# The fused q/k/v projection of the last token tile: sample rows stored as a high/low pair in one stationary operand, with the related scratch buffers and semaphores

A Trainium2 kernel in raw Bass, reviewed for correctness before it was run.

## The reference

~~~python
import math, functools
import jax, jax.numpy as jnp
from jax import lax
import numpy as np
D_MODEL = 1024
BATCH = 1
SEQ = 1024
DEPTH = 1
DEC_BATCH = 1
DEC_SEQ = 64
PAST_LEN = 2048
CHUNK = 64
QBLOCK = 128
N_HEADS = 8
HEAD_DIM = 64
ATTN_W = N_HEADS * HEAD_DIM
CONV_CH = 512
CONV_W = 31
D_FF = 2816
FFN_CONV_W = 3
N_IN = 3 * ATTN_W + 2 * CONV_CH + 2 * D_MODEL
SPLITS = (ATTN_W, 2 * ATTN_W, 3 * ATTN_W, 3 * ATTN_W + CONV_CH,
          3 * ATTN_W + 2 * CONV_CH, 3 * ATTN_W + 2 * CONV_CH + D_MODEL)
EPS = 1e-6
kernel_name = "hybrid_stickbreak_conformer_convffn_stream_step"
def rmsnorm(x, g):
    xf = x.astype(jnp.float32)
    y = xf * lax.rsqrt(jnp.mean(xf * xf, axis=-1, keepdims=True) + EPS)
    return (y * g.astype(jnp.float32)).astype(x.dtype)
def layernorm(x, g, b):
    xf = x.astype(jnp.float32)
    mu = jnp.mean(xf, axis=-1, keepdims=True)
    xc = xf - mu
    y = xc * lax.rsqrt(jnp.mean(xc * xc, axis=-1, keepdims=True) + EPS)
    return (y * g.astype(jnp.float32) + b.astype(jnp.float32)).astype(x.dtype)
def causal_dwconv(x, buf, w, b):
    width, ch = w.shape
    xp = jnp.concatenate([buf.astype(x.dtype), x], axis=1)
    y = lax.conv_general_dilated(xp, w[:, None, :].astype(x.dtype), window_strides=(1,),
                                 padding='VALID', dimension_numbers=('NWC', 'WIO', 'NWC'),
                                 feature_group_count=ch)
    return y + b, xp[:, -(width - 1):]
def sb_attend(q, k, v, q_pos, k_pos):
    z = jnp.einsum('bqhd,bkhd->bhqk', q.astype(jnp.float32), k.astype(jnp.float32)) * (HEAD_DIM ** -0.5)
    mask = k_pos[None, :] < q_pos[:, None]
    log_one_minus = jnp.where(mask, jax.nn.log_sigmoid(-z), 0.0)
    between = lax.cumsum(log_one_minus, axis=3, reverse=True) - log_one_minus
    weights = jnp.where(mask, jnp.exp(jax.nn.log_sigmoid(z) + between), 0.0)
    return jnp.einsum('bhqk,bkhd->bqhd', weights, v.astype(jnp.float32))
def sb_prompt(q, k, v):
    b, s, h, d = q.shape
    nb = s // QBLOCK
    qb = q.reshape(b, nb, QBLOCK, h, d).transpose(1, 0, 2, 3, 4)
    qpos = jnp.arange(s).reshape(nb, QBLOCK)
    kpos = jnp.arange(s)
    out = lax.map(lambda a: sb_attend(a[0], k, v, a[1], kpos), (qb, qpos))
    return out.transpose(1, 0, 2, 3, 4).reshape(b, s, h, d)
def sb_sample(q, k, v, k_past, v_past):
    p = k_past.shape[1]
    t = q.shape[1]
    k_all = jnp.concatenate([k_past.astype(k.dtype), k], axis=1)
    v_all = jnp.concatenate([v_past.astype(v.dtype), v], axis=1)
    return sb_attend(q, k_all, v_all, p + jnp.arange(t), jnp.arange(p + t))
def layer(x, conv_buf, ffn_buf, attend, norm1_g, w_in, b_in, q_norm_g, k_norm_g, w_attn_out,
          dw_w, dw_b, cn_g, cn_b, w_conv_out, b_conv_out, w_out, norm2_g, w_up,
          ffn_dw_w, ffn_dw_b, w_down):
    b, t, _ = x.shape
    h = rmsnorm(x, norm1_g)
    proj = h @ w_in + b_in
    q, k, v, glu_a, glu_b, g_attn, g_conv = jnp.split(proj, SPLITS, axis=-1)
    q = rmsnorm(q.reshape(b, t, N_HEADS, HEAD_DIM), q_norm_g)
    k = rmsnorm(k.reshape(b, t, N_HEADS, HEAD_DIM), k_norm_g)
    v = v.reshape(b, t, N_HEADS, HEAD_DIM)
    a = attend(q, k, v).astype(x.dtype).reshape(b, t, ATTN_W) @ w_attn_out
    u = glu_a * jax.nn.sigmoid(glu_b)
    c, new_conv = causal_dwconv(u, conv_buf, dw_w, dw_b)
    c = jax.nn.silu(layernorm(c, cn_g, cn_b)) @ w_conv_out + b_conv_out
    x = x + (jax.nn.sigmoid(g_attn) * a + jax.nn.sigmoid(g_conv) * c) @ w_out
    up, new_ffn = causal_dwconv(rmsnorm(x, norm2_g) @ w_up, ffn_buf, ffn_dw_w, ffn_dw_b)
    gate, val = jnp.split(up, 2, axis=-1)
    x = x + (jax.nn.silu(gate) * val) @ w_down
    return x, k, v, new_conv, new_ffn
def setup_inputs(seed: int = 0) -> dict:
    key = jax.random.key(seed)
    ks = jax.random.split(key, 32)
    f32 = jnp.float32
    nrm = lambda k, shape, s: jax.random.normal(k, shape, f32) * s
    gain = lambda k, shape: 1.0 + 0.02 * jax.random.normal(k, shape, f32)
    return {
        "x_prompt": nrm(ks[0], (BATCH, SEQ, D_MODEL), 1.0),
        "x_sample": nrm(ks[1], (DEC_BATCH, DEC_SEQ, D_MODEL), 1.0),
        "cache_sb_k": nrm(ks[2], (DEPTH, DEC_BATCH, PAST_LEN, N_HEADS, HEAD_DIM), 1.0),
        "cache_sb_v": nrm(ks[3], (DEPTH, DEC_BATCH, PAST_LEN, N_HEADS, HEAD_DIM), 1.0),
        "state_conv": nrm(ks[4], (DEPTH, DEC_BATCH, CONV_W - 1, CONV_CH), 0.5),
        "state_ffn_conv": nrm(ks[5], (DEPTH, DEC_BATCH, FFN_CONV_W - 1, 2 * D_FF), 1.0),
        "norm1_g": gain(ks[6], (DEPTH, D_MODEL)),
        "w_in": nrm(ks[7], (DEPTH, D_MODEL, N_IN), D_MODEL ** -0.5),
        "b_in": nrm(ks[8], (DEPTH, N_IN), 0.02),
        "q_norm_g": gain(ks[9], (DEPTH, HEAD_DIM)),
        "k_norm_g": gain(ks[10], (DEPTH, HEAD_DIM)),
        "w_attn_out": nrm(ks[11], (DEPTH, ATTN_W, D_MODEL), ATTN_W ** -0.5),
        "dw_w": nrm(ks[12], (DEPTH, CONV_W, CONV_CH), CONV_W ** -0.5),
        "dw_b": nrm(ks[13], (DEPTH, CONV_CH), 0.02),
        "cn_g": gain(ks[14], (DEPTH, CONV_CH)),
        "cn_b": nrm(ks[15], (DEPTH, CONV_CH), 0.02),
        "w_conv_out": nrm(ks[16], (DEPTH, CONV_CH, D_MODEL), CONV_CH ** -0.5),
        "b_conv_out": nrm(ks[17], (DEPTH, D_MODEL), 0.02),
        "w_out": nrm(ks[18], (DEPTH, D_MODEL, D_MODEL), D_MODEL ** -0.5),
        "norm2_g": gain(ks[19], (DEPTH, D_MODEL)),
        "w_up": nrm(ks[20], (DEPTH, D_MODEL, 2 * D_FF), D_MODEL ** -0.5),
        "ffn_dw_w": nrm(ks[21], (DEPTH, FFN_CONV_W, 2 * D_FF), FFN_CONV_W ** -0.5),
        "ffn_dw_b": nrm(ks[22], (DEPTH, 2 * D_FF), 0.02),
        "w_down": nrm(ks[23], (DEPTH, D_FF, D_MODEL), D_FF ** -0.5),
        "final_g": gain(ks[24], (D_MODEL,)),
    }
def reference(x_prompt, x_sample, cache_sb_k, cache_sb_v, state_conv, state_ffn_conv,
              norm1_g, w_in, b_in, q_norm_g, k_norm_g, w_attn_out, dw_w, dw_b, cn_g, cn_b,
              w_conv_out, b_conv_out, w_out, norm2_g, w_up, ffn_dw_w, ffn_dw_b, w_down, final_g):
    bp = x_prompt.shape[0]
    conv_zero = jnp.zeros((bp, CONV_W - 1, CONV_CH), x_prompt.dtype)
    ffn_zero = jnp.zeros((bp, FFN_CONV_W - 1, 2 * D_FF), x_prompt.dtype)
    xp, xs = x_prompt, x_sample
    kp, vp, ks_, vs_, cp, cs, fp, fs = [], [], [], [], [], [], [], []
    for l in range(DEPTH):
        w = (norm1_g[l], w_in[l], b_in[l], q_norm_g[l], k_norm_g[l], w_attn_out[l],
             dw_w[l], dw_b[l], cn_g[l], cn_b[l], w_conv_out[l], b_conv_out[l], w_out[l],
             norm2_g[l], w_up[l], ffn_dw_w[l], ffn_dw_b[l], w_down[l])
        xp, k1, v1, c1, f1 = layer(xp, conv_zero, ffn_zero, sb_prompt, *w)
        attend_s = functools.partial(sb_sample, k_past=cache_sb_k[l], v_past=cache_sb_v[l])
        xs, k2, v2, c2, f2 = layer(xs, state_conv[l], state_ffn_conv[l], attend_s, *w)
        kp.append(k1); vp.append(v1); cp.append(c1); fp.append(f1)
        ks_.append(k2); vs_.append(v2); cs.append(c2); fs.append(f2)
    y_prompt = rmsnorm(xp, final_g)
    y_sample = rmsnorm(xs, final_g)
    return (y_prompt, y_sample, jnp.stack(kp), jnp.stack(vp), jnp.stack(ks_), jnp.stack(vs_),
            jnp.stack(cp), jnp.stack(cs), jnp.stack(fp), jnp.stack(fs))
_drawn_inputs = setup_inputs
def setup_inputs(seed=0):
    import zlib
    import numpy as np
    out = dict(_drawn_inputs(seed))
    spreads = {}
    factors = {'q_norm_g': 53.983,
     'dw_b': 4.344,
     'cn_g': 7.491,
     'cn_b': 8.0,
     'b_conv_out': 5.238,
     'norm2_g': 2.804,
     'ffn_dw_b': 4.219,
     'final_g': 8.13}
    for name, (base, spread) in spreads.items():
        noise = np.random.default_rng([zlib.crc32(name.encode()), seed]).standard_normal(out[name].shape)
        drawn = base * np.exp(spread * noise) if base else spread * noise
        out[name] = __import__('jax').numpy.asarray(drawn.astype(out[name].dtype))
    for name, factor in factors.items():
        out[name] = (out[name] * factor).astype(out[name].dtype)
    return out
~~~

## The kernel before

This version passed the check below.

Parts that the change does not touch are left out, as marked.

~~~python
from contextlib import ExitStack
import concourse.bass as bass
from concourse import mybir
from concourse.bass import ds
F32 = mybir.dt.float32
F32R = mybir.dt.float32r
BF16 = mybir.dt.bfloat16
ALU = mybir.AluOpType
ACT = mybir.ActivationFunctionType
AX_X = mybir.AxisListType.X
P = 128
D = 1024
SEQ, DEC, PAST = 1024, 64, 2048
T = SEQ + DEC
H, DH = 8, 64
AW = H * DH
CC, CW = 512, 31
FF, FW = 2816, 3
KT = D // P
NT = (T + P - 1) // P
PAIRS = H // 2
TOK = [P * t for t in range(NT - 1)] + [T - P]
CHUNKS = [(0, 364), (364, 728), (728, T)]
EPS = 1e-6
QB = 64
NB = T // QB
UCOLS = CW - 1 + T + CW - 1
U_SAMPLE = CW - 1 + SEQ
COUT = SEQ + CW - 1 + DEC
NSLOT = 5
# ... lines 31 to 43 left out
UNITS = attention_units()
NU = len(UNITS)
ROUNDS = [tuple(range(u, min(u + 2, NU))) for u in range(0, NU, 2)]
NR = len(ROUNDS) + 2
PASTS = [u for u, x in enumerate(UNITS) if x[6] is not None]
# ... lines 49 to 52 left out
WT_JOBS = ["k0", "k1", "k2", "q0", "q1", "q2"]
for _r in range(NR):
    WT_JOBS += [f"w{u}" for u in units_of(_r - 2)] + [f"past{j}" for j in pasts_of(_r + 1)]
NWT = len(WT_JOBS)
def build(nc, a, o, scr):
    ctx = ExitStack()
    with ctx:
        def sb(name, shape, dt=F32, c=ctx):
            return c.enter_context(nc.sbuf_tensor(name, shape, dt))
        def sem(name):
            return ctx.enter_context(nc.semaphore(name))
        bank = [ctx.enter_context(nc.psum_tensor(f"bank{i}", [P, 512], F32)) for i in range(8)]
        ident = sb("ident", [P, P])
        identb = sb("identb", [P, P], BF16)
        maskb = sb("maskb", [P, 2, P], BF16)
        prm = sb("prm", [P, 88])
        dww = sb("dww", [P, 4, CW])
        ffw = sb("ffw", [P, FW, 44])
        epst = sb("epst", [P, 1])
        conv_state = sb("conv_state", [P, 4, CW - 1])
        ffn_state = sb("ffn_state", [P, 2, 44])
        PRM_BIN, PRM_DWB, PRM_CNG, PRM_CNB, PRM_BCO, PRM_FDB = 0, 24, 28, 32, 36, 44
        utail = sb("utail", [P, 4, 2 * (CW - 1)])
        wraw = sb("wraw", [P, 2, KT * P])
        whi = sb("whi", [P, NSLOT, KT * P], F32R)
        wlo = sb("wlo", [P, NSLOT, KT * P], F32R)
        hctx = ctx.enter_context(ExitStack())
        hhi = sb("hhi", [P, KT, T], F32R, hctx)
        hlo = sb("hlo", [P, KT, T], F32R, hctx)
        w_in = a["w_in"][0].rearrange("(k p) n -> p k n", p=P)
        def gate_col(g):
            return 3 * AW + 2 * CC + D * (g % 2) + P * (g // 2)
        def gate_bias(g):
            at = PRM_BIN + 8 + KT * (g % 2) + g // 2
            return prm[:, at:at + 1]
        def later(n, least=1):
            return not isinstance(n, int) or n >= least
        def split_passes(x_hi, x_lo, y_hi, y_lo):
            return ((x_hi, y_hi), (x_hi, y_lo), (x_lo, y_hi))
        qctx = ctx.enter_context(ExitStack())
        stage = sb("stage", [P, NT, 3 * P], c=qctx)
        bqkv = sb("bqkv", [P, 3 * P], c=qctx)
        gqk = sb("gqk", [P, 2 * P], c=qctx)
        ssq = sb("ssq", [P, NT * 4], c=qctx)
        junk = sb("junk", [P, 4, DH], c=qctx)
        raw_in = [sem(f"raw_in{i}") for i in range(2)]
        hi_done, lo_done = sem("hi_done"), sem("lo_done")
        g_in2, b_in2 = sem("g_in2"), sem("b_in2")
        pj_ready, qkv_ev, stat_done = sem("pj_ready"), sem("qkv_ev"), sem("stat_done")
        b_ev, a_ev, kv_out, v_copy, wt_ready = sem("b_ev"), sem("a_ev"), sem("kv_out"), sem("v_copy"), sem("wt_ready")
        gate_ev, gate_out2, c_out, o_out = sem("gate_ev"), sem("gate_out2"), sem("c_out"), sem("o_out")
        PJ, XB = bank[0:2], bank[2:6]
        PREP_BEFORE_RAW = [0, -1, 1, 2, 3]
        RAW_USES = ((3, {0: 0, 2: 1, 4: 2}), (2, {1: 0, 3: 1}))
        def raw_count(s, p):
            if s % 2 == 0 and p == 0:
                return {0: 1, 4: 2}[s]
            per, at = RAW_USES[s % 2]
            return per * p + at[s] + s % 2
        def load_slot(sp, s, p, col):
            need = 1 if p == 0 and s == 4 else PREP_BEFORE_RAW[s] + 5 * p
            if later(need):
                sp.wait_ge(lo_done, need)
            sp.dma_start(wraw[:, s % 2, :].rearrange("p (k n) -> p k n", k=KT),
                         w_in[:, :, ds(col, P)]).then_inc(raw_in[s % 2], 16)
        def load_qkv(sp, s, p):
            load_slot(sp, s, p, AW * s + P * p)
        def load_ab(sp, x, p):
# ... lines 121 to 123 left out
                         a["b_in"][0, 0:3 * AW].rearrange("(x n) -> x n", x=3)[:, ds(P * p, P)]
                         .partition_broadcast(P)).then_inc(b_in2, 16)
        def slot_lo(eng, s, p):
            eng.wait_ge(hi_done, 5 * p + s + 1)
            eng.tensor_tensor(wlo[:, s, :], wraw[:, s % 2, :], whi[:, s, :].bitcast(F32),
                               ALU.subtract).then_inc(lo_done, 1)
        def slot_hi(act, s, p):
            act.wait_ge(raw_in[s % 2], 16 * raw_count(s, p))
            if isinstance(p, int) and p == 5:
                act.wait_ge(pj_ready, 15 * PAIRS + 3 * s + 3)
            elif later(p):
                act.wait_ge(pj_ready, 15 * p - 6 if s < 3 else 15 * p)
            act.activation(whi[:, s, :], wraw[:, s % 2, :], ACT.Copy).then_inc(hi_done, 1)
        def qkv_stats(act, p, t):
            act.wait_ge(qkv_ev, NT * p + t + 1)
            if t > 0 or later(p):
                act.wait_ge(stat_done, NT * p + t)
            for g in range(4):
                ins = act.activation(junk[:, g, :], stage[:, t, DH * g:DH * g + DH], ACT.Square,
                                     accum_out=ssq[:, 4 * t + g:4 * t + g + 1])
            ins.then_inc(stat_done, 1)
        def qkv_evac(dve, p, t):
            dve.wait_ge(pj_ready, 15 * p + t + 1)
            if t == 0:
                dve.wait_ge(b_in2, 16 * p + 16)
                if later(p):
                    dve.wait_ge(kv_out, 64 * p)
                    dve.wait_ge(v_copy, p)
                    dve.wait_ge(wt_ready, NWT * (p - 1) + 6)
            dve.tensor_tensor(stage[:, t, :], PJ[t % 2][:, 0:3 * P], bqkv[:, :], ALU.add).then_inc(qkv_ev, 1)
        def qkv_half(pe, p, t, half):
            if half == 0:
                if t == 0:
                    pe.wait_ge(lo_done, 5 * p + 3)
                if t >= 2:
                    pe.wait_ge(qkv_ev, NT * p + t - 1)
                elif later(p):
                    pe.wait_ge(a_ev, 3 * p)
                    pe.wait_ge(b_ev, 3 * p)
            tok = slice(TOK[t], TOK[t] + P)
            for k in range(4 * half, 4 * half + 4):
                ws = slice(P * k, P * k + P)
                for n, (x, w) in enumerate(split_passes(hhi, hlo, whi, wlo)):
                    mm = pe.matmul(PJ[t % 2][:, 0:3 * P], x[:, k, tok], w[:, 0:3, ws],
                                   start=(k == 0 and n == 0), stop=(k == KT - 1 and n == 2))
            if half:
                mm.then_inc(pj_ready, 1)
        with ExitStack() as c1:
            xt = sb("xt", [P, 3, D], c=c1)
            sq = sb("sq", [P, 2, D], c=c1)
            wraw2, raw2_in = sb("wraw2", [P, KT * P], c=c1), sem("raw2_in")
            g1 = sb("g1", [P, D], c=c1)
            ss = sb("ss1", [P, NT], c=c1)
            sd = sb("sd1", [P, NT + 1], c=c1)
            rs = sb("rs1", [P, NT], c=c1)
            prm_rows = sb("prm_rows", [88, P], c=c1)
            dww_rows = sb("dww_rows", [CW, CC], c=c1)
            ffw_rows = sb("ffw_rows", [44, FW, P], c=c1)
            fst_rows = sb("fst_rows", [44, 2, P], c=c1)
            cst_rows = sb("cst_rows", [CW - 1, CC], c=c1)
            x_in = [sem(f"x_in{i}") for i in range(3)]
            par_in, g_in = sem("par_in"), sem("g_in")
            const_done, maskf_done = sem("const_done"), sem("maskf_done")
            maskf = sb("maskf", [P, 2, P], c=c1)
            sq_done, sd_done, rs_done1 = sem("sq_done"), sem("sd_done"), sem("rs_done1")
            xn_done, xt_ready = sem("xn_done"), sem("xt_ready")
            h_hi_done, h_lo_done = sem("h_hi_done"), sem("h_lo_done")
            par_ready, par_done = sem("par_ready"), sem("par_done")
            block = c1.enter_context(nc.Block())
            @block.sync
            def _(sp):
                def load_x(t):
                    if t >= 3:
                        sp.wait_ge(xt_ready, t - 2)
                    if t < NT - 1:
                        sp.dma_start(xt[:, t % 3, :], a["x_prompt"][0, P * t:P * t + P, :]).then_inc(x_in[t % 3], 16)
                    else:
                        sp.dma_start(xt[0:64, t % 3, :], a["x_prompt"][0, SEQ - 64:SEQ, :]).then_inc(x_in[t % 3], 16)
                        sp.dma_start(xt[64:P, t % 3, :], a["x_sample"][0]).then_inc(x_in[t % 3], 16)
                load_x(0)
                sp.dma_start(g1[:, :], a["norm1_g"][0:1, :].to_broadcast([P, D])).then_inc(g_in, 16)
                load_qkv(sp, 0, 0)
                load_x(1)
                load_qkv(sp, 1, 0)
                sp.dma_start(wraw2[:, :].rearrange("p (k n) -> p k n", k=KT),
# ... lines 209 to 220 left out
                sp.dma_start(ffw_rows[:, :, :], a["ffn_dw_w"][0].rearrange("w (r c) -> r w c", c=P)).then_inc(par_in, 16)
                sp.dma_start(fst_rows[:, :, :], a["state_ffn_conv"][0, 0].rearrange("w (r c) -> r w c", c=P)).then_inc(par_in, 16)
                sp.dma_start(cst_rows[:, :], a["state_conv"][0, 0]).then_inc(par_in, 16)
                for t in range(4, NT):
                    load_x(t)
                    if t in (5, 6):
                        load_ab(sp, t - 5, 0)
                for x, name in enumerate(("q_norm_g", "k_norm_g")):
                    for hd in range(2):
                        sp.dma_start(gqk[:, P * x + DH * hd:P * x + DH * hd + DH],
                                     a[name][0:1, :].to_broadcast([P, DH])).then_inc(g_in2, 16)
                load_qkv(sp, 0, 1)
                load_qkv(sp, 1, 1)
            @block.gpsimd
            def _(pool):
                pool.memset(ident[:, :], 0.0).then_inc(maskf_done, 1)
                pool.memset(maskf[:, :, :], 0.0).then_inc(maskf_done, 1)
                pool.memset(epst[:, :], EPS).then_inc(maskf_done, 1)
                pool.wait_ge(maskf_done, 3)
                pool.affine_select(out=ident[:, :], in_=ident[:, :], compare_op=ALU.not_equal, fill=1.0, base=0,
                                   pattern=[[-1, P]], channel_multiplier=1).then_inc(maskf_done, 1)
                pool.wait_ge(maskf_done, 4)
                pool.affine_select(out=maskf[:, 0, :], in_=maskf[:, 0, :], compare_op=ALU.is_gt, fill=-1e30, base=0,
                                   pattern=[[-1, P]], channel_multiplier=1).then_inc(maskf_done, 1)
                for half in range(2):
                    rows = slice(64 * half, 64 * half + 64)
                    pool.wait_ge(maskf_done, 5 + half)
                    pool.affine_select(out=maskf[rows, 1, :], in_=maskf[rows, 1, :], compare_op=ALU.is_gt,
                                       fill=-1e30, base=64, pattern=[[-1, P]],
                                       channel_multiplier=1).then_inc(maskf_done, 1)
                pool.wait_ge(maskf_done, 7)
                pool.memset(maskf[:, 1, 0:64], -1e30).then_inc(maskf_done, 1)
            def hi_parts(act, t):
                for j in range(2):
                    act.wait_ge(xt_ready, t + 1)
                    new = 64 if t == NT - 1 else 0
                    act.activation(hhi[:, 4 * j:4 * j + 4, TOK[t] + new:TOK[t] + P],
                                   XB[2 * (t % 2) + j][:, :].rearrange("p (k t) -> p k t", k=4)[:, :, new:],
                                   ACT.Copy).then_inc(h_hi_done, 1)
            def third_hi(act):
                act.wait_ge(raw2_in, 16)
                act.activation(whi[:, 2, :], wraw2[:, :], ACT.Copy).then_inc(hi_done, 1)
            def third_lo(dve):
                dve.wait_ge(hi_done, 3)
                dve.tensor_tensor(wlo[:, 2, :], wraw2[:, :], whi[:, 2, :].bitcast(F32), ALU.subtract).then_inc(lo_done, 1)
            @block.scalar
            def _(act):
# ... lines 268 to 281 left out
                    if t >= 1:
                        hi_parts(act, t - 1)
                    if t == 1:
                        slot_hi(act, 1, 0)
                        third_hi(act)
                    if t in (4, 6):
                        slot_hi(act, 1 + t // 2, 0)
                    if t >= 5:
                        qkv_stats(act, 0, t - 5)
                hi_parts(act, NT - 1)
                for t in range(NT - 5, NT - 1):
                    qkv_stats(act, 0, t)
            @block.vector
            def _(dve):
                def lo_parts(t):
                    for j in range(2):
                        dve.wait_ge(h_hi_done, 2 * t + j + 1)
                        new = 64 if t == NT - 1 else 0
                        dve.tensor_tensor(hlo[:, 4 * j:4 * j + 4, TOK[t] + new:TOK[t] + P],
                                          XB[2 * (t % 2) + j][:, :].rearrange("p (k t) -> p k t", k=4)[:, :, new:],
                                          hhi[:, 4 * j:4 * j + 4, TOK[t] + new:TOK[t] + P].bitcast(F32),
                                          ALU.subtract).then_inc(h_lo_done, 1)
                def parameters():
                    dve.wait_ge(maskf_done, 8)
                    dve.tensor_copy(identb[:, :], ident[:, :]).then_inc(const_done, 1)
                    dve.tensor_copy(maskb[:, :, :], maskf[:, :, :]).then_inc(const_done, 1)
                    dve.wait_ge(par_ready, 1)
                    b4, b5 = bank[6], bank[7]
                    dve.tensor_copy(prm[:, :], b4[:, 0:88]).then_inc(par_done, 1)
                    dve.tensor_copy(ffw[:, :, :], b4[:, 88:220].rearrange("p (w r) -> p w r", w=3)).then_inc(par_done, 1)
                    dve.tensor_copy(ffn_state[:, :, :], b4[:, 220:308].rearrange("p (w r) -> p w r", w=2)).then_inc(par_done, 1)
                    dve.tensor_copy(dww[:, :, :], b5[:, 0:128].rearrange("p (k w) -> p k w", k=4)[:, :, 0:CW]).then_inc(par_done, 1)
                    dve.tensor_copy(conv_state[:, :, :],
                                    b5[:, 128:256].rearrange("p (k w) -> p k w", k=4)[:, :, 0:CW - 1]).then_inc(par_done, 1)
                dve.wait_ge(g_in, 16)
                for t in range(NT):
                    dve.wait_ge(sd_done, t + 1)
# ... lines 319 to 337 left out
                    qkv_evac(dve, 0, t)
            @block.tensor
            def _(pe):
                def parameters():
                    pe.wait_ge(par_in, 160)
                    b4, b5 = bank[6], bank[7]
                    pe.transpose(b4[:, 0:88], prm_rows[:, :], ident[0:88, 0:88])
                    for w in range(FW):
                        pe.transpose(b4[:, 88 + 44 * w:132 + 44 * w], ffw_rows[:, w, :], ident[0:44, 0:44])
                    for w in range(2):
                        pe.transpose(b4[:, 220 + 44 * w:264 + 44 * w], fst_rows[:, w, :], ident[0:44, 0:44])
                    for k in range(4):
                        pe.transpose(b5[:, 32 * k:32 * k + CW], dww_rows[:, P * k:P * k + P], ident[0:CW, 0:CW])
                        mm = pe.transpose(b5[:, 128 + 32 * k:128 + 32 * k + CW - 1], cst_rows[:, P * k:P * k + P],
                                          ident[0:CW - 1, 0:CW - 1])
                    mm.then_inc(par_ready, 1)
                def qkv_job(t):
                    pe.wait_ge(h_lo_done, 2 * t + 2)
                    for half in range(2):
                        qkv_half(pe, 0, t, half)
                pe.wait_ge(maskf_done, 4)
                for t in range(NT):
                    pe.wait_ge(xn_done, t + 1)
                    if t >= 2:
                        pe.wait_ge(h_lo_done, 2 * (t - 1))
                    for k in range(KT):
                        mm = pe.transpose(XB[2 * (t % 2) + k // 4][:, (k % 4) * P:(k % 4 + 1) * P],
                                          xt[:, t % 3, k * P:(k + 1) * P], ident[:, :])
                    mm.then_inc(xt_ready, 1)
                    if t == 4:
                        parameters()
                    if t >= 1:
                        qkv_job(t - 1)
                qkv_job(NT - 1)
        with ExitStack() as c2:
            vnew = sb("vnew", [P, NT, P], c=c2)
            kT = sb("kT", [P, T], c=c2)
# ... lines 375 to 398 left out
            ZB, WB, OB = bank[2:4], bank[4:6], bank[6:8]
            AB_ROUND = {9: (0, 1), 10: (2,), 11: (3,), 12: (4,), 13: (5,), 14: (6,), 15: (7,), 16: (8, 9, 10, 11)}
            GATE_ROUND = {r: (2 * r, 2 * r + 1) if r < 13 else (13 + r,) for r in range(NR)}
            B_EVAC_ROUND, A_EVAC_ROUND = {10: 0, 14: 1}, {12: 0, 16: 1}
            NORM_ROUND = {11: 0, 12: 1, 13: 2}
            HI_ROUND, LO_ROUND = {9: 0, 10: 1, 13: 2}, {10: 0, 12: 1, 14: 2}
# ... lines 405 to 415 left out
            TAPS = dealt([[0, 0, 0, 0, 0, 0, 0, 0, 0, 0, 0, 0, 0, 0, 0, 0, 0],
# ... lines 417 to 426 left out
            def _(sp):
# ... lines 428 to 448 left out
                def store_kv(p):
                    sp.wait_ge(norm_done, 3 * p + 3)
                    for x, name in ((1, "k"), (2, "v")):
                        dst = o[f"{name}_prompt"][0, 0].rearrange("(t r) h d -> r t (h d)", r=P)
                        sp.dma_start(dst[:, :, ds(P * p, P)], stage[:, 0:NT - 1, P * x:P * x + P]).then_inc(kv_out, 16)
                        dst = o[f"{name}_sample"][0, 0].rearrange("t h d -> t (h d)")
                        sp.dma_start(dst[:, ds(P * p, P)], stage[64:P, NT - 1, P * x:P * x + P]).then_inc(kv_out, 16)
                def store_c(p):
                    sp.wait_ge(tap_done, CW * p + CW)
                    dst = scr["c"][ds(p, 1)].rearrange("a p t -> (a p) t")
                    sp.dma_start(dst[:, 0:SEQ], c_sb[:, 0:SEQ]).then_inc(c_out, 16)
                    sp.dma_start(dst[:, SEQ:T], c_sb[:, U_SAMPLE:COUT]).then_inc(c_out, 16)
                def store_o(p):
                    sp.wait_ge(o_ev, 3 * p + 3)
# ... lines 463 to 515 left out
            def _(act):
# ... lines 517 to 537 left out
                def roots(p):
                    act.wait_ge(stat_done, NT * p + NT)
                    act.activation(sdq[:, :], ssq[:, :], ACT.Sqrt, bias=epst[:, 0:1], scale=1.0 / DH).then_inc(sdq_done, 1)
                def copy_v(p):
                    act.wait_ge(qkv_ev, NT * p + NT)
                    if later(p):
                        act.wait_ge(av_done, NU * (p - 1) + PASTS[0])
                    act.activation(vnew[:, :, :], stage[:, :, 2 * P:3 * P], ACT.Copy).then_inc(v_copy, 1)
                def qk_evac(p, n):
                    act.wait_ge(wt_ready, NWT * p + n + 1)
# ... lines 548 to 554 left out
                    else:
                        t0, b0, n_ = (512 * j, 0, 512) if j < 2 else (SEQ, P - DEC, DEC)
                        ins = act.activation((kT if n < 3 else qT)[:, t0:t0 + n_], b[:, b0:b0 + n_], ACT.Copy)
                    ins.then_inc(act_ev, 1)
                def sig(p, s):
                    n = UNITS[s][3]
# ... lines 561 to 568 left out
                    act.activation(sn[:, s % 2, 512 - n:512], z, ACT.Sigmoid, scale=-DH ** -0.5)
                    act.activation(sg[:, s % 4, 0:n], z, ACT.Sigmoid, scale=DH ** -0.5).then_inc(sig_done, 1)
                def w_evac(p, s):
                    n = UNITS[s][3]
# ... lines 573 to 583 left out
                def o_evac(p, g):
# ... lines 585 to 591 left out
                    for hd in range(2):
                        r = slice(DH * hd, DH * hd + DH)
                        ins = act.activation(o_sb[r, SEQ:T], OB[0][r, QB * hd:QB * hd + QB], ACT.Copy)
                    ins.then_inc(o_ev, 1)
                def gate_evac(n):
                    g, c = n // 3, n % 3
# ... lines 598 to 670 left out
            def _(dve):
# ... lines 672 to 676 left out
                def a_evac(p, c):
# ... lines 678 to 685 left out
                    for x0, x1 in parts:
                        at = x0 + (CW - 1 if x0 < SEQ else 2 * (CW - 1))
                        ins = dve.scalar_tensor_tensor(
                            out=u[:, ds(p % 2, 1), at:at + x1 - x0].rearrange("p a t -> p (a t)"),
                            in0=PJ[(10 + 2 * c) % 2][:, x0 - c0:x1 - c0], scalar=bias, in1=sigb[:, x0 - c0:x1 - c0],
                            op0=ALU.add, op1=ALU.mult)
                    ins.then_inc(a_ev, 1)
                def tap(p, k):
                    if k == 0:
# ... lines 695 to 700 left out
                    if k == 0:
                        dve.tensor_scalar(c_sb[:, :], x, w, prm[:, ds(PRM_DWB + p, 1)], ALU.mult, ALU.add).then_inc(tap_done, 1)
                    else:
                        dve.wait_ge(tap_done, CW * p + k)
                        dve.scalar_tensor_tensor(out=c_sb[:, :], in0=x, scalar=w, in1=c_sb[:, :], op0=ALU.mult,
                                                 op1=ALU.add).then_inc(tap_done, 1)
                def norm(p, third):
                    if third == 0:
# ... lines 709 to 712 left out
                        dve.wait_ge(rsq_done, p + 1)
                        dve.wait_ge(qkv_ev, NT * p + NT)
                        if isinstance(p, int) and p == 0:
                            dve.wait_ge(g_in2, 64)
                    t0 = 3 * third
                    x = stage[:, t0:t0 + 3, 0:2 * P].rearrange("p t (g d) -> p t g d", d=DH)
                    dve.tensor_tensor(x, x, rsq[:, 4 * t0:4 * t0 + 12].rearrange("p (t g) -> p t g", g=4).unsqueeze(3)
                                      .to_broadcast([P, 3, 4, DH]), ALU.mult).then_inc(m1_done, 1)
                    dve.wait_ge(m1_done, 3 * p + third + 1)
                    y = stage[:, t0:t0 + 3, 0:2 * P]
# ... lines 723 to 779 left out
            def _(pe):
# ... lines 781 to 785 left out
                def ab_half(p, n, half):
                    if half == 0:
                        if n == 0:
                            pe.wait_ge(lo_done, 5 * p + 5)
                        if n < 2:
                            pe.wait_ge(qkv_ev, NT * p + 8 + n)
                        elif n % 2 == 0:
                            pe.wait_ge(b_ev, 3 * p + n // 2)
# ... lines 794 to 977 left out
        O_AT = (2, 3, 0, 1)
# ... lines 979 to 981 left out
        NG = 2 * KT
        FIRST_FFN = [(0, 0), (1, 1), (2, 2), (3, 3)]
# ... lines 984 to 1012 left out
        def make_lo(eng, sems, n, parity, dst, hi):
            eng.wait_ge(sems[1], n + 1)
            eng.tensor_tensor(dst, wraw[:, parity, :], hi.bitcast(F32), ALU.subtract).then_inc(sems[2], 1)
        with ExitStack() as c3:
            chi, clo = pinned("chi", 0), pinned("clo", 1)
# ... lines 1018 to 1066 left out
            def _(pool):
                pool.memset(ones[:, :], 1.0 / CC).then_inc(ones_done, 1)
                def c_lo(c):
                    c0, c1_ = CHUNKS[c]
                    pool.wait_ge(chi_done, c + 1)
                    pool.tensor_tensor(clo[:, :, c0:c1_], craw[:, :, c0:c1_], chi[:, :, c0:c1_].bitcast(F32),
                                       ALU.subtract).then_inc(clo_done, 1)
                pool.wait_ge(lo_done, 29)
                slot_lo(pool, 4, 5)
# ... lines 1076 to 1080 left out
            def _(act):
# ... lines 1082 to 1089 left out
                def squares(c):
                    c0, c1_ = CHUNKS[c]
                    act.wait_ge(xc_done, c + 1)
                    if c:
                        act.wait_ge(var_ready, c)
                    act.activation(csq[:, :, 0:c1_ - c0], craw[:, :, c0:c1_], ACT.Square).then_inc(csq_done, 1)
                def roots():
                    for c, (c0, c1_) in enumerate(CHUNKS):
# ... lines 1098 to 1100 left out
                def sigmoids(c):
# ... lines 1102 to 1107 left out
                    for m in range(4):
                        ins = act.activation(csig[:, m, 0:c1_ - c0], craw[:, m, c0:c1_], ACT.Sigmoid,
                                             scale=prm[:, PRM_CNG + m:PRM_CNG + m + 1],
                                             bias=prm[:, PRM_CNB + m:PRM_CNB + m + 1])
                    ins.then_inc(csig_done, 1)
                def c_hi(c):
                    c0, c1_ = CHUNKS[c]
# ... lines 1115 to 1141 left out
            def _(dve):
                def sum_channels(c, src, out, half_done, done):
                    n = CHUNKS[c][1] - CHUNKS[c][0]
                    dve.tensor_tensor(csq[:, 0:2, 0:n], src[:, 0:2], src[:, 2:4], ALU.add).then_inc(half_done, 1)
                    dve.wait_ge(half_done, c + 1)
                    dve.tensor_tensor(out, csq[:, 0, 0:n], csq[:, 1, 0:n], ALU.add).then_inc(done, 1)
                dve.wait_ge(c_in, 64)
                for c, (c0, c1_) in enumerate(CHUNKS):
# ... lines 1150 to 1152 left out
                for c, (c0, c1_) in enumerate(CHUNKS):
                    dve.wait_ge(mean_ready, c + 1)
                    x = craw[:, :, c0:c1_]
                    dve.tensor_tensor(x, x, bank[4 + c][:, 0:c1_ - c0].unsqueeze(1).to_broadcast([P, 4, c1_ - c0]),
                                      ALU.subtract).then_inc(xc_done, 1)
                for c, (c0, c1_) in enumerate(CHUNKS):
                    dve.wait_ge(csq_done, c + 1)
# ... lines 1160 to 1167 left out
                for c, (c0, c1_) in enumerate(CHUNKS):
                    dve.wait_ge(csig_done, c + 1)
                    dve.wait_ge(cn_done, c + 1)
                    for m in range(4):
                        ins = dve.tensor_scalar(craw[:, m, c0:c1_], craw[:, m, c0:c1_],
                                                prm[:, PRM_CNG + m:PRM_CNG + m + 1], prm[:, PRM_CNB + m:PRM_CNB + m + 1],
                                                ALU.mult, ALU.add)
                    ins.then_inc(caff_done, 1)
                    dve.wait_ge(caff_done, c + 1)
                    dve.tensor_tensor(craw[:, :, c0:c1_], craw[:, :, c0:c1_], csig[:, :, 0:c1_ - c0],
# ... lines 1178 to 1217 left out
        CH_OF_TOK = [next(c for c in range(3) if CHUNKS[c][1] >= t0 + P) for t0 in TOK]
        def sample_down_job(pe, d, w_slots, i, down_ev, down_ready, lo_sem, lo_need, joined, banks=(4, 5, 6, 7)):
# ... lines 1220 to 1230 left out
            mm.then_inc(down_ready, 1)
        def sample_down_add(dve, d, i, down_ready, down_ev, main_added, joined, banks=(4, 5, 6, 7)):
            half = d % 2
            b, y = bank[banks[d % len(banks)]], x1[0:DEC, NT - 1, 512 * half:512 * half + 512]
# ... lines 1235 to 1237 left out
            if joined:
                dve.tensor_tensor(y, b[0:DEC, :], y, ALU.add).then_inc(down_ev, 1)
                return
            dve.tensor_tensor(y, b[0:DEC, :], y, ALU.add).then_inc(main_added, 1)
            dve.wait_ge(main_added, 2 * i + half + 1)
            dve.tensor_tensor(y, b[DEC:P, :], y, ALU.add).then_inc(down_ev, 1)
        def down_job(pe, d, acts, w_slots, i, down_ev, down_ready, lo_sem, lo_need, w_sem, w_need, banks=(4, 5, 6, 7)):
            t, half = d // 2, d % 2
# ... lines 1246 to 1260 left out
        def down_add(dve, d, i, down_ready, down_ev, banks=(4, 5, 6, 7)):
# ... lines 1262 to 1265 left out
            y = x1[:, t, 512 * half:512 * half + 512]
            dve.tensor_tensor(y, bank[banks[d % len(banks)]][:, :], y, ALU.add).then_inc(down_ev, 1)
        w_out_slots = [(whi[:, 3 + k, :], wlo[:, 3 + k, :]) for k in range(2)]
        mlh = sb("mlh", [P, 2, 2 * T], F32R)
# ... lines 1270 to 1272 left out
        NI = KT // 2
        with ExitStack() as c4:
# ... lines 1275 to 1284 left out
            def _(sp):
# ... lines 1286 to 1294 left out
                def load_x1(part):
# ... lines 1296 to 1298 left out
                    if part == 2:
                        sp.dma_start(x1[0:DEC, NT - 1, :], a["x_sample"][0]).then_inc(x1_in, 16)
                def round_(i, last):
                    for j in range(2):
# ... lines 1303 to 1321 left out
            def _(pool):
                def round_(i, slots):
                    for j in range(2):
                        for c, (c0, c1_) in enumerate(CHUNKS):
# ... lines 1326 to 1329 left out
                            if end < c1_:
                                ins = pool.tensor_tensor(mlo_sample[:, j, :], mixa[:, (3 * j + c) % 2, end - c0:c1_ - c0],
                                                         mhi[:, j, SEQ:T].bitcast(F32), ALU.subtract)
                            ins.then_inc(m_lo_done, 1)
                    for k, slot in enumerate(slots):
                        make_lo(pool, raw4, 4 * i + k, k % 2, wlo[:, slot, :], whi[:, slot, :])
# ... lines 1336 to 1367 left out
            def _(dve):
                def mix(i, j, c):
# ... lines 1370 to 1377 left out
                    dve.scalar_tensor_tensor(out=mixc[:, x, 0:n], in0=bank[b % 4][:, 0:n],
                                             scalar=prm[:, ds(PRM_BCO + 2 * i + j, 1)], in1=gch[:, c, 1, 0:n],
                                             op0=ALU.add, op1=ALU.mult).then_inc(ac_ev, 1)
                    dve.wait_ge(ac_ready, 12 * i + b + 2)
                    dve.tensor_tensor(mixa[:, x, 0:n], bank[(b + 1) % 4][:, 0:n], gch[:, c, 0, 0:n],
                                      ALU.mult).then_inc(ac_ev, 1)
                    dve.wait_ge(ac_ev, 12 * i + b + 2)
                    dve.tensor_tensor(mixa[:, x, 0:n], mixa[:, x, 0:n], mixc[:, x, 0:n], ALU.add).then_inc(mix_done, 1)
                def round_(i):
                    for j in range(2):
# ... lines 1388 to 1394 left out
                for c, (c0, c1_) in enumerate(CHUNKS):
                    for m in (0, 2):
                        dve.wait_ge(o_hi_done, 2 * c + m // 2 + 1)
                        dve.tensor_tensor(olo[:, m:m + 2, c0:c1_], oraw[:, O_AT[m]:O_AT[m] + 2, c0:c1_],
                                          ohi[:, m:m + 2, c0:c1_].bitcast(F32), ALU.subtract).then_inc(o_lo_done, 1)
                round_(0)
                dve.wait_ge(x1_in, 64)
# ... lines 1402 to 1444 left out
        FT = FF // P
        NF = FT // 2
        with ExitStack() as c5:
# ... lines 1448 to 1465 left out
            with ExitStack() as c5a:
# ... lines 1467 to 1469 left out
                LAST = NI - 1
                DB = (6, 7)
# ... lines 1472 to 1569 left out
            with ExitStack() as c5b:
                UPC = 2 + SEQ + 2 + DEC
                NCH = [(0, 364), (364, 728), (728, UPC - 2)]
# ... lines 1573 to 1601 left out
                def _(sp):
# ... lines 1603 to 1611 left out
                    for t in range(NT):
# ... lines 1613 to 1615 left out
                        else:
                            sp.dma_start(o["y_sample"][0], yst[0:DEC, t % 2, :]).then_inc(y_out[t % 2], 16)
                        if t == 3:
                            sp.wait_ge(ft_done, 1)
# ... lines 1620 to 1630 left out
                def _(act):
                    def copy_up(i, tau, c):
# ... lines 1633 to 1640 left out
                        for x0, x1_, sh in pieces(c):
                            ins = act.activation(up[:, x, x0 + sh + 2:x1_ + sh + 2],
                                                 bank[(3 * tau + c) % 4][:, x0 - c0:x1_ - c0], ACT.Copy)
                        ins.then_inc(up_ev, 1)
                        if c == 1:
                            act.activation(up[:, x, SEQ + 2:SEQ + 4], ffn_state[:, :, ds(tile_at(tau, i), 1)]
# ... lines 1647 to 1658 left out
                    def g_hi(i, j, c):
# ... lines 1660 to 1662 left out
                        for x0, x1_, sh in pieces(c):
                            n0 = sh - NCH[c][0]
                            ins = act.activation(ghi[:, j, x0:x1_], cvv[:, (3 * j + c) % 2, x0 + n0:x1_ + n0], ACT.Copy)
                        ins.then_inc(g_hi_done, 1)
                    def gating(i, tau, c):
                        if tau % 2:
# ... lines 1669 to 1677 left out
                    PREP_AT = {(1, 0): 0, (1, 1): 1, (1, 2): 2, (2, 0): 3, (3, 0): 4, (0, 0): 5}
# ... lines 1679 to 1699 left out
                    for t in range(NT):
# ... lines 1701 to 1703 left out
                        r, at = slice(0, DEC if t == NT - 1 else P), slice(NT + t, NT + t + 1)
                        act.activation(ysq[r, :], x1[r, t, :], ACT.Square, accum_out=ss5[r, at]).then_inc(fss_done, 1)
                        act.wait_ge(fss_done, t + 1)
                        act.activation(sd5[r, at], ss5[r, at], ACT.Sqrt, bias=epst[r, 0:1],
# ... lines 1708 to 1714 left out
                def _(dve):
# ... lines 1716 to 1760 left out
                    LO_AT = {(1, 1): 0, (1, 2): 1, (2, 0): 2, (2, 1): 3, (3, 1): 4}
# ... lines 1762 to 1857 left out
_INS = ["x_prompt", "x_sample", "cache_sb_k", "cache_sb_v", "state_conv", "state_ffn_conv", "norm1_g", "w_in", "b_in",
        "q_norm_g", "k_norm_g", "w_attn_out", "dw_w", "dw_b", "cn_g", "cn_b", "w_conv_out", "b_conv_out", "w_out",
        "norm2_g", "w_up", "ffn_dw_w", "ffn_dw_b", "w_down", "final_g"]
_OUTS = {
# ... lines 1862 to 1867 left out
_SCRATCH = {"o": (PAIRS, P, T), "c": (PAIRS, P, T), "gate": (2 * KT, P, T)}
def kernel(**inputs):
# ... lines 1870 to 1874 left out
    for name in _INS:
        arrays[f"in_{name}"] = _np.ascontiguousarray(inputs[name])
        a[name] = nc.dram_tensor(f"in_{name}", arrays[f"in_{name}"].shape, F32, kind="ExternalInput").ap()
    o = {n: nc.dram_tensor(f"out_{n}", s, F32, kind="ExternalOutput").ap() for n, s in _OUTS.items()}
    scr = {n: nc.dram_tensor(f"scr_{n}", s, F32, kind="Internal").ap() for n, s in _SCRATCH.items()}
# ... lines 1880 to 1883 left out
~~~

## The change

The last token tile used to repeat 64 prompt rows and run three split-precision passes. The change appends the low part of the 64 sample tokens to `hhi`, so one 128-column stationary operand holds sample-high and sample-low side by side. Two passes, against `whi` and `wlo`, then give all the products. The vector engine adds the two PSUM halves and the bias into `stage[64:P, NT - 1, :]`, the unused upper half is zeroed once, and the statistics scratch shrinks to make room.

~~~diff
--- before.py
+++ after.py
@@ -76,9 +76,9 @@
         wraw = sb("wraw", [P, 2, KT * P])
         whi = sb("whi", [P, NSLOT, KT * P], F32R)
         wlo = sb("wlo", [P, NSLOT, KT * P], F32R)
         hctx = ctx.enter_context(ExitStack())
-        hhi = sb("hhi", [P, KT, T], F32R, hctx)
+        hhi = sb("hhi", [P, KT, T + DEC], F32R, hctx)
         hlo = sb("hlo", [P, KT, T], F32R, hctx)
         w_in = a["w_in"][0].rearrange("(k p) n -> p k n", p=P)
         def gate_col(g):
             return 3 * AW + 2 * CC + D * (g % 2) + P * (g // 2)
@@ -93,13 +93,14 @@
         stage = sb("stage", [P, NT, 3 * P], c=qctx)
         bqkv = sb("bqkv", [P, 3 * P], c=qctx)
         gqk = sb("gqk", [P, 2 * P], c=qctx)
         ssq = sb("ssq", [P, NT * 4], c=qctx)
-        junk = sb("junk", [P, 4, DH], c=qctx)
+        junk = sb("junk", [P, 2, DH], c=qctx)
         raw_in = [sem(f"raw_in{i}") for i in range(2)]
         hi_done, lo_done = sem("hi_done"), sem("lo_done")
         g_in2, b_in2 = sem("g_in2"), sem("b_in2")
         pj_ready, qkv_ev, stat_done = sem("pj_ready"), sem("qkv_ev"), sem("stat_done")
+        main_added = sem("main_added")
         b_ev, a_ev, kv_out, v_copy, wt_ready = sem("b_ev"), sem("a_ev"), sem("kv_out"), sem("v_copy"), sem("wt_ready")
         gate_ev, gate_out2, c_out, o_out = sem("gate_ev"), sem("gate_out2"), sem("c_out"), sem("o_out")
         PJ, XB = bank[0:2], bank[2:6]
         PREP_BEFORE_RAW = [0, -1, 1, 2, 3]
@@ -138,9 +139,9 @@
             act.wait_ge(qkv_ev, NT * p + t + 1)
             if t > 0 or later(p):
                 act.wait_ge(stat_done, NT * p + t)
             for g in range(4):
-                ins = act.activation(junk[:, g, :], stage[:, t, DH * g:DH * g + DH], ACT.Square,
+                ins = act.activation(junk[:, g % 2, :], stage[:, t, DH * g:DH * g + DH], ACT.Square,
                                      accum_out=ssq[:, 4 * t + g:4 * t + g + 1])
             ins.then_inc(stat_done, 1)
         def qkv_evac(dve, p, t):
             dve.wait_ge(pj_ready, 15 * p + t + 1)
@@ -149,9 +150,15 @@
                 if later(p):
                     dve.wait_ge(kv_out, 64 * p)
                     dve.wait_ge(v_copy, p)
                     dve.wait_ge(wt_ready, NWT * (p - 1) + 6)
-            dve.tensor_tensor(stage[:, t, :], PJ[t % 2][:, 0:3 * P], bqkv[:, :], ALU.add).then_inc(qkv_ev, 1)
+            if t < NT - 1:
+                dve.tensor_tensor(stage[:, t, :], PJ[t % 2][:, 0:3 * P], bqkv[:, :], ALU.add).then_inc(qkv_ev, 1)
+                return
+            y = stage[64:P, t, :]
+            dve.tensor_tensor(y, PJ[t % 2][0:64, 0:3 * P], bqkv[64:P, :], ALU.add).then_inc(main_added, 1)
+            dve.wait_ge(main_added, p + 1)
+            dve.tensor_tensor(y, PJ[t % 2][64:P, 0:3 * P], y, ALU.add).then_inc(qkv_ev, 1)
         def qkv_half(pe, p, t, half):
             if half == 0:
                 if t == 0:
                     pe.wait_ge(lo_done, 5 * p + 3)
@@ -162,8 +169,13 @@
                     pe.wait_ge(b_ev, 3 * p)
             tok = slice(TOK[t], TOK[t] + P)
             for k in range(4 * half, 4 * half + 4):
                 ws = slice(P * k, P * k + P)
+                if t == NT - 1:
+                    for n, w in enumerate((whi, wlo)):
+                        mm = pe.matmul(PJ[t % 2][:, 0:3 * P], hhi[:, k, SEQ:SEQ + P], w[:, 0:3, ws],
+                                       start=(k == 0 and n == 0), stop=(k == KT - 1 and n == 1))
+                    continue
                 for n, (x, w) in enumerate(split_passes(hhi, hlo, whi, wlo)):
                     mm = pe.matmul(PJ[t % 2][:, 0:3 * P], x[:, k, tok], w[:, 0:3, ws],
                                    start=(k == 0 and n == 0), stop=(k == KT - 1 and n == 2))
             if half:
@@ -186,9 +198,10 @@
             const_done, maskf_done = sem("const_done"), sem("maskf_done")
             maskf = sb("maskf", [P, 2, P], c=c1)
             sq_done, sd_done, rs_done1 = sem("sq_done"), sem("sd_done"), sem("rs_done1")
             xn_done, xt_ready = sem("xn_done"), sem("xt_ready")
-            h_hi_done, h_lo_done = sem("h_hi_done"), sem("h_lo_done")
+            copy_lo = sem("copy_lo")
+            h_hi_done, h_lo_done, stage_init = sem("h_hi_done"), sem("h_lo_done"), sem("stage_init")
             par_ready, par_done = sem("par_ready"), sem("par_done")
             block = c1.enter_context(nc.Block())
             @block.sync
             def _(sp):
@@ -235,8 +248,9 @@
             def _(pool):
                 pool.memset(ident[:, :], 0.0).then_inc(maskf_done, 1)
                 pool.memset(maskf[:, :, :], 0.0).then_inc(maskf_done, 1)
                 pool.memset(epst[:, :], EPS).then_inc(maskf_done, 1)
+                pool.memset(stage[0:64, NT - 1, :], 0.0).then_inc(stage_init, 1)
                 pool.wait_ge(maskf_done, 3)
                 pool.affine_select(out=ident[:, :], in_=ident[:, :], compare_op=ALU.not_equal, fill=1.0, base=0,
                                    pattern=[[-1, P]], channel_multiplier=1).then_inc(maskf_done, 1)
                 pool.wait_ge(maskf_done, 4)
@@ -296,8 +310,13 @@
                 def lo_parts(t):
                     for j in range(2):
                         dve.wait_ge(h_hi_done, 2 * t + j + 1)
                         new = 64 if t == NT - 1 else 0
+                        if new:
+                            dve.tensor_tensor(hhi[:, 4 * j:4 * j + 4, T:T + DEC],
+                                              XB[2 * (t % 2) + j][:, :].rearrange("p (k t) -> p k t", k=4)[:, :, new:],
+                                              hhi[:, 4 * j:4 * j + 4, TOK[t] + new:TOK[t] + P].bitcast(F32),
+                                              ALU.subtract).then_inc(copy_lo, 1)
                         dve.tensor_tensor(hlo[:, 4 * j:4 * j + 4, TOK[t] + new:TOK[t] + P],
                                           XB[2 * (t % 2) + j][:, :].rearrange("p (k t) -> p k t", k=4)[:, :, new:],
                                           hhi[:, 4 * j:4 * j + 4, TOK[t] + new:TOK[t] + P].bitcast(F32),
                                           ALU.subtract).then_inc(h_lo_done, 1)
@@ -352,8 +371,10 @@
                                           ident[0:CW - 1, 0:CW - 1])
                     mm.then_inc(par_ready, 1)
                 def qkv_job(t):
                     pe.wait_ge(h_lo_done, 2 * t + 2)
+                    if t == NT - 1:
+                        pe.wait_ge(copy_lo, 2)
                     for half in range(2):
                         qkv_half(pe, 0, t, half)
                 pe.wait_ge(maskf_done, 4)
                 for t in range(NT):
~~~

## The check

The check is the build for the chip, then a run in the instruction-level simulator with its race detector on. The run must end, and the outputs must be finite and agree with the reference within bounds. The ways it can end:

A. it passes
B. a data race: two accesses to the same memory (SBUF, PSUM or DRAM) that nothing orders, a PSUM bank conflict among them
C. a semaphore race: a wait that different increments can meet, or an increment or clear that is not ordered with a wait and can change what the wait sees
D. deadlock or hang: instructions wait on each other for ever, whether the build finds the cycle, the simulator stops, or the run times out
E. NaN or inf turns up in an output or on the way
F. wrong values: finite, but they differ from the reference by more than the check allows
G. a read of memory that was never written or still holds another tile's data, or an access out of bounds
H. the build refuses the kernel: no space, an operand or instruction that the hardware rules do not allow, or a check of the builder such as low-precision accumulation
I. the chip stops the program with an error

## The review, before the run

**Indices and arithmetic.** T = 1088, SEQ = 1024, DEC = 64 and NT = 9. `hhi[:, k, SEQ:SEQ + P]` covers 1024..1151, and `hhi` is now T + DEC = 1152 wide, so it is in bounds. PSUM rows 0:64 get hi·(whi+wlo) and rows 64:128 get lo·(whi+wlo). Their sum is the old three products plus lo·lo, so the result is slightly more exact. `start` falls at k=0, n=0 and `stop` at k=7, n=1. After the `continue`, `mm` is still the last matmul, so `pj_ready` still rises once per tile.

**Evacuation.** The first add reads PSUM at partition 0 and `bqkv[64:P]`, and writes partition 64. It has only one SBUF input, so the start-partition rule for two SBUF inputs does not bite. `sample_down_add` already mixes halves this way with `b[DEC:P, :]`. The second add re-reads `y` after `dve.wait_ge(main_added, p + 1)`, with one increment per pair. `qkv_ev` rises once, on the second add, so PE cannot reuse PJ[0] early: `ab_half` with n=1 waits for NT·p+9.

**New `hhi` columns.** DVE writes them in `lo_parts` and `copy_lo` reaches 2. PE waits `copy_lo` 2 before tile 8 of pair 0. Later pairs inherit that order. The extra PSUM read comes before the `h_lo_done` increment in the same queue.

**Zeroed rows of `stage`.** `stage_init` is raised and never waited on. Pool's later `affine_select` raises `maskf_done` to 4, PE waits for 4 before any transpose, and all ACT and DVE work on tile 8 follows PE. Pool finishes in order; `m_lo_done` already relies on that. The rows stay finite and zero: rsq is about 1000, and 0·1000·gain is 0. `store_kv` and the last `qk_evac` take only rows 64:128. The zero V rows appear to meet the keys masked by `maskf[:, 1, 0:64]`, though the unit code is hidden.

**Space.** `hhi` grows by 8·64·4 = 2048 bytes per partition and `junk` shrinks by 512, a net 1536. The attention block's buffers are mostly hidden. Trimming `junk` suggests the space is tight. The semaphore name `main_added` might also be taken later; this cannot be seen.

**`junk`, the place that deserves the least trust.** `qkv_stats` issues four ACT instructions back to back, and only the last increments `stat_done`. With four slots they wrote disjoint memory. With `junk[:, g % 2, :]`, g=2 writes the bytes of g=0 and g=3 those of g=1, with no wait between them.

The existing line `act.wait_ge(stat_done, NT * p + t)` makes ACT wait on its own earlier statistics for every call but the first. Within a pair, the `ssq` columns differ for each t. `junk` is therefore the only thing that wait can protect between tiles. The old code thus treats a write after a write on one engine as needing a semaphore, and spent four slots to avoid one inside a tile.

The other visible scratch reuse is also fenced, for example `ysq` by `fss_done`. The new aliasing has no such fence: the wait at the head of the call covers only the previous tile. The values are discarded, so no output would be wrong, but a race detector judges the access and not its use.

The escape is a detector that accepts same-engine writes in program order, or accepts one intervening instruction.

Chances: A 29%, B 53%, C 1%, D 1%, E 1%, F 3%, G 2%, H 9%, I 1%.

Forecast: B

## The result

The version failed with a data race.

~~~text
RaceCondition: Single-core race (core 0)
WRITE(junk) without proper synchronization with prior op WRITE(junk) which is Activation instruction #28, but this WRITE is only synchronized with Activation instructions through #24.
Prior Instruction I-186 : ACT Activation wait:S[qkv_ev]>=1 out=[dt.float32@junk_set:[[128, 128], [1, 64]], dt.float32@ssq_set:[[36, 128], [1, 1]]] in=[dt.float32@stage_set:[[3456, 128], [1, 64]], 0, 1, 0] func=ActivationFunctionType.Square 
Current Instruction I-188 : ACT Activation out=[dt.float32@junk_set:[[128, 128], [1, 64]], dt.float32@ssq_set+2:[[36, 128], [1, 1]]] in=[dt.float32@stage_set+128:[[3456, 128], [1, 64]], 0, 1, 0] func=ActivationFunctionType.Square 
~~~

## The repair

A later version passed the same check. Against the failing version:

~~~diff
--- before.py
+++ after.py
@@ -88,24 +88,24 @@
         def later(n, least=1):
             return not isinstance(n, int) or n >= least
         def split_passes(x_hi, x_lo, y_hi, y_lo):
             return ((x_hi, y_hi), (x_hi, y_lo), (x_lo, y_hi))
         qctx = ctx.enter_context(ExitStack())
         stage = sb("stage", [P, NT, 3 * P], c=qctx)
         bqkv = sb("bqkv", [P, 3 * P], c=qctx)
         gqk = sb("gqk", [P, 2 * P], c=qctx)
         ssq = sb("ssq", [P, NT * 4], c=qctx)
-        junk = sb("junk", [P, 2, DH], c=qctx)
+        junk = sb("junk", [P, 4, DH], BF16, qctx)
         raw_in = [sem(f"raw_in{i}") for i in range(2)]
         hi_done, lo_done = sem("hi_done"), sem("lo_done")
         g_in2, b_in2 = sem("g_in2"), sem("b_in2")
         pj_ready, qkv_ev, stat_done = sem("pj_ready"), sem("qkv_ev"), sem("stat_done")
-        main_added = sem("main_added")
+        main_added, stage_init = sem("main_added"), sem("stage_init")
         b_ev, a_ev, kv_out, v_copy, wt_ready = sem("b_ev"), sem("a_ev"), sem("kv_out"), sem("v_copy"), sem("wt_ready")
         gate_ev, gate_out2, c_out, o_out = sem("gate_ev"), sem("gate_out2"), sem("c_out"), sem("o_out")
         PJ, XB = bank[0:2], bank[2:6]
         PREP_BEFORE_RAW = [0, -1, 1, 2, 3]
         RAW_USES = ((3, {0: 0, 2: 1, 4: 2}), (2, {1: 0, 3: 1}))
         def raw_count(s, p):
             if s % 2 == 0 and p == 0:
                 return {0: 1, 4: 2}[s]
             per, at = RAW_USES[s % 2]
@@ -134,33 +134,34 @@
                 act.wait_ge(pj_ready, 15 * PAIRS + 3 * s + 3)
             elif later(p):
                 act.wait_ge(pj_ready, 15 * p - 6 if s < 3 else 15 * p)
             act.activation(whi[:, s, :], wraw[:, s % 2, :], ACT.Copy).then_inc(hi_done, 1)
         def qkv_stats(act, p, t):
             act.wait_ge(qkv_ev, NT * p + t + 1)
             if t > 0 or later(p):
                 act.wait_ge(stat_done, NT * p + t)
             for g in range(4):
-                ins = act.activation(junk[:, g % 2, :], stage[:, t, DH * g:DH * g + DH], ACT.Square,
+                ins = act.activation(junk[:, g, :], stage[:, t, DH * g:DH * g + DH], ACT.Square,
                                      accum_out=ssq[:, 4 * t + g:4 * t + g + 1])
             ins.then_inc(stat_done, 1)
         def qkv_evac(dve, p, t):
             dve.wait_ge(pj_ready, 15 * p + t + 1)
             if t == 0:
                 dve.wait_ge(b_in2, 16 * p + 16)
                 if later(p):
                     dve.wait_ge(kv_out, 64 * p)
                     dve.wait_ge(v_copy, p)
                     dve.wait_ge(wt_ready, NWT * (p - 1) + 6)
             if t < NT - 1:
                 dve.tensor_tensor(stage[:, t, :], PJ[t % 2][:, 0:3 * P], bqkv[:, :], ALU.add).then_inc(qkv_ev, 1)
                 return
             y = stage[64:P, t, :]
+            dve.wait_ge(stage_init, 1)
             dve.tensor_tensor(y, PJ[t % 2][0:64, 0:3 * P], bqkv[64:P, :], ALU.add).then_inc(main_added, 1)
             dve.wait_ge(main_added, p + 1)
             dve.tensor_tensor(y, PJ[t % 2][64:P, 0:3 * P], y, ALU.add).then_inc(qkv_ev, 1)
         def qkv_half(pe, p, t, half):
             if half == 0:
                 if t == 0:
                     pe.wait_ge(lo_done, 5 * p + 3)
                 if t >= 2:
                     pe.wait_ge(qkv_ev, NT * p + t - 1)
@@ -194,19 +195,19 @@
             fst_rows = sb("fst_rows", [44, 2, P], c=c1)
             cst_rows = sb("cst_rows", [CW - 1, CC], c=c1)
             x_in = [sem(f"x_in{i}") for i in range(3)]
             par_in, g_in = sem("par_in"), sem("g_in")
             const_done, maskf_done = sem("const_done"), sem("maskf_done")
             maskf = sb("maskf", [P, 2, P], c=c1)
             sq_done, sd_done, rs_done1 = sem("sq_done"), sem("sd_done"), sem("rs_done1")
             xn_done, xt_ready = sem("xn_done"), sem("xt_ready")
             copy_lo = sem("copy_lo")
-            h_hi_done, h_lo_done, stage_init = sem("h_hi_done"), sem("h_lo_done"), sem("stage_init")
+            h_hi_done, h_lo_done = sem("h_hi_done"), sem("h_lo_done")
             par_ready, par_done = sem("par_ready"), sem("par_done")
             block = c1.enter_context(nc.Block())
             @block.sync
             def _(sp):
                 def load_x(t):
                     if t >= 3:
                         sp.wait_ge(xt_ready, t - 2)
                     if t < NT - 1:
                         sp.dma_start(xt[:, t % 3, :], a["x_prompt"][0, P * t:P * t + P, :]).then_inc(x_in[t % 3], 16)
~~~

## Which parts matter

Each of these was run through the same check:

- the repair without its part at lines 158 to 158 (from `dve.tensor_tensor(y, PJ[t % 2][0:64, 0:3 * P], bqkv[64:P, :], ALU.add)`) of the failing version: passed the check
- only the part of the repair at lines 102 to 102 (from `main_added = sem("main_added")`) of the failing version: was refused by the build ("AssertionError: semaphore name "stage_init" already allocated /   line 1901, in kernel: build(nc, a, o, scr) /   line 203, in build: h_hi_done, h_lo_done, stage_init = sem("h_hi_done"), sem("h_lo_done"), sem("stage_init")")
- only the part of the repair at lines 143 to 143 (from `ins = act.activation(junk[:, g % 2, :], stage[:, t, DH * g:DH * g + DH`) of the failing version: was refused by the build ("IndexError: index 2 for dimension 1 is out of range [0, 2) for [128, 2, 64]. Note bass does not support negative indexing. /   line 1901, in kernel: build(nc, a, o, scr) /   line 280, in build: @block.scalar")
- the repair without its part at lines 97 to 97 (from `junk = sb("junk", [P, 2, DH], c=qctx)`) of the failing version: was refused by the build ("IndexError: index 2 for dimension 1 is out of range [0, 2) for [128, 2, 64]. Note bass does not support negative indexing. /   line 1902, in kernel: build(nc, a, o, scr) /   line 281, in build: @block.scalar")
- the repair without its part at lines 203 to 203 (from `h_hi_done, h_lo_done, stage_init = sem("h_hi_done"), sem("h_lo_done"),`) of the failing version: was refused by the build ("AssertionError: semaphore name "stage_init" already allocated /   line 1902, in kernel: build(nc, a, o, scr) /   line 204, in build: h_hi_done, h_lo_done, stage_init = sem("h_hi_done"), sem("h_lo_done"), sem("stage_init")")
- only the part of the repair at lines 97 to 97 (from `junk = sb("junk", [P, 2, DH], c=qctx)`) of the failing version: failed with a data race, as before

## Why

**The fault.** The change declared `junk = sb("junk", [P, 2, DH], c=qctx)` and made the statistics write `junk[:, g % 2, :]`. `qkv_stats` issues four activations in a row, g = 0 to 3. With two slots, g = 2 writes the bytes of g = 0, and g = 3 writes the bytes of g = 1.

Nothing in the loop orders these pairs. Only the last activation carries `ins.then_inc(stat_done, 1)`. The wait on `stat_done` stands at the head of the call, so it covers earlier calls and not the writes of the current one. On the first call (p = 0, t = 0) that wait is skipped altogether by `if t > 0 or later(p)`.

**How the message arises.** The operands identify the two instructions.

- I-186 waits on `qkv_ev` for 1, reads `stage_set` at offset 0 and accumulates into `ssq_set` at offset 0. That is g = 0 of p = 0, t = 0.
- I-188 reads `stage_set+128` and accumulates into `ssq_set+2`. Since 128 = DH · 2, that is g = 2 of the same call.
- Both write `junk_set` at offset 0, 64 elements per partition.
- I-188 shows no wait. The checker knows Activation only through #24, while the first write is #28.

One activation, g = 1, lies between them, and the checker does not count it as ordering. The `ssq` columns differ for each g, so `junk` is the only overlap. By the same reading g = 3 against g = 1 has the same fault, but the tool stopped at the first pair.

**What removes it.** Two parts of the repair do so together: `junk = sb("junk", [P, 4, DH], BF16, qctx)` and the return to `junk[:, g, :]`.

- Each of the four activations again has its own slot, so no two writes of one call meet. The wait at the head of the call then orders reuse between calls.
- Four bf16 slots take 4 · 64 · 2 = 512 bytes per partition, the same as two fp32 slots (2 · 64 · 4). The saving made for the wider `hhi` is kept.
- This is a cure, since the unordered overlap no longer exists.

The runs show that both parts are needed. With only the declaration changed, the race remained. With only the index changed, or with everything except the declaration, the build stopped with an IndexError on index 2.

The narrower dtype is safe for the sums. The Trainium skill (page "ScalarE activation tables: per-element evaluation and per-set limits") says the accumulator output adds the fp32 results, and the repaired version passed.

**What is unrelated.** `dve.wait_ge(stage_init, 1)` is not needed by the check, because the repair without it passed. The move of `stage_init` to the outer declaration adds no ordering by itself. The outer declaration cannot be added while the inner one stays, because a semaphore name may be allocated once; the two builds that declared it twice were refused for that.

**Not settled.** The declaration and index parts alone, without the `stage_init` lines, were not run. The run without the wait comes close, since the moved declaration adds no ordering. A wait between g = 1 and g = 2 with two slots was not run either.

## On a chip

Probably no harm to results: in the printed code nothing reads `junk`, and each sum goes to its own `ssq` column through the accumulator, so the order of the two discarded writes cannot reach an output. This rests on the code; no run on a chip is shown, and lines left out could in principle use `junk`.

## The review in hindsight

The review was right in letter and cause. The deciding step was to ask what `act.wait_ge(stat_done, NT * p + t)` protects. Within a pair the `ssq` columns differ for each tile, so between those tiles the wait serves `junk`, and the old code already treated two writes on one engine as needing a semaphore.

From there it named the pair the tool reported: "g=2 writes the bytes of g=0". It also saw that the wait at the head covers earlier work and not the writes of the current call.

The escape it left open, a detector that accepts program order or one intervening instruction, is closed by the message, where g = 1 lies between the two writes.

Nothing in the runs contradicts its side findings. The repaired version keeps the wider `hhi`, the 512-byte `junk` and the name `main_added`, and it passed. The repair without the wait on `stage_init` also passed, which agrees with the review's argument that other semaphores already order the memset.

## What to carry to other kernels

When a change shrinks a scratch buffer by cycling its slots, list every write between two waits and check that no two share a slot. An output that nobody reads is still a write to the race detector, and program order on one engine did not count as ordering here, even with another instruction in between. If space is the reason, a narrower dtype with the full number of slots can save the same bytes without aliasing; check then that the value that matters leaves through another output, such as the accumulator, and that the memory written accepts the narrower dtype.
